# A change to a kernel

A Trainium2 kernel in Tile. Each change is traced through the code before it is run; then its result is given, and at the end why.

## The inputs

From the reference program:

~~~python
D_MODEL = 2048
BATCH = 1
SEQ = 256
DEPTH = 1
HEAD_DIM = 128
N_Q_HEADS = D_MODEL // HEAD_DIM
N_KV_HEADS = N_Q_HEADS // 4
Q_PER_KV = N_Q_HEADS // N_KV_HEADS
ATTN_WIDTH = N_Q_HEADS * HEAD_DIM
KV_WIDTH = N_KV_HEADS * HEAD_DIM
AXIS_ROPE_DIM = HEAD_DIM // 2
ROPE_THETA = 10000.0
Q_BLOCK = 128
FOURIER_GROUPS = 8
FOURIER_GROUP_DIM = 128
FOURIER_WIDTH = FOURIER_GROUPS * FOURIER_GROUP_DIM
N_BRANCHES = 2
IN_WIDTH = ATTN_WIDTH + 2 * KV_WIDTH + FOURIER_WIDTH + N_BRANCHES * D_MODEL
SPLIT_POINTS = [ATTN_WIDTH, ATTN_WIDTH + KV_WIDTH, ATTN_WIDTH + 2 * KV_WIDTH,
                ATTN_WIDTH + 2 * KV_WIDTH + FOURIER_WIDTH]
D_FF = ((8 * D_MODEL // 3 + 255) // 256) * 256
MACARON_WEIGHT = 0.5
GRID_W = 64
EPS = 1e-6
kernel_name = "hybrid_gated_fnet_axial_gqa_macaron"
_drawn_inputs = setup_inputs
def setup_inputs(seed: int = 0) -> dict:
    key = jax.random.key(seed)
    ks = jax.random.split(key, 21)
    def w(k, shape, fan_in):
        return jax.random.normal(k, shape, jnp.float32) * (fan_in ** -0.5)
    def gain(k, shape):
        return 1.0 + 0.05 * jax.random.normal(k, shape, jnp.float32)
    L = DEPTH
    return {
        "x": jax.random.normal(ks[0], (BATCH, SEQ, D_MODEL), jnp.float32),
        "ffn1_pre_g": gain(ks[1], (L, D_MODEL)),
        "ffn1_w_gate": w(ks[2], (L, D_MODEL, D_FF), D_MODEL),
        "ffn1_w_up": w(ks[3], (L, D_MODEL, D_FF), D_MODEL),
        "ffn1_w_down": w(ks[4], (L, D_FF, D_MODEL), D_FF),
        "ffn1_post_g": gain(ks[5], (L, D_MODEL)),
        "mix_pre_g": gain(ks[6], (L, D_MODEL)),
        "w_in": w(ks[7], (L, D_MODEL, IN_WIDTH), D_MODEL),
        "b_gate": 0.1 * jax.random.normal(ks[8], (L, N_BRANCHES, D_MODEL), jnp.float32),
        "q_norm_g": gain(ks[9], (L, HEAD_DIM)),
        "k_norm_g": gain(ks[10], (L, HEAD_DIM)),
        "w_attn_o": w(ks[11], (L, ATTN_WIDTH, D_MODEL), ATTN_WIDTH),
        "w_fourier": w(ks[12], (L, FOURIER_WIDTH, D_MODEL), FOURIER_WIDTH),
        "w_out": w(ks[13], (L, D_MODEL, D_MODEL), D_MODEL),
        "mix_post_g": gain(ks[14], (L, D_MODEL)),
        "ffn2_pre_g": gain(ks[15], (L, D_MODEL)),
        "ffn2_w_gate": w(ks[16], (L, D_MODEL, D_FF), D_MODEL),
        "ffn2_w_up": w(ks[17], (L, D_MODEL, D_FF), D_MODEL),
        "ffn2_w_down": w(ks[18], (L, D_FF, D_MODEL), D_FF),
        "ffn2_post_g": gain(ks[19], (L, D_MODEL)),
    }
def setup_inputs(seed=0):
    import zlib
    import numpy as np
    out = dict(_drawn_inputs(seed))
    spreads = {}
    factors = {'q_norm_g': 8.0, 'k_norm_g': 8.0, 'ffn2_post_g': 3.685}
    for name, (base, spread) in spreads.items():
        noise = np.random.default_rng([zlib.crc32(name.encode()), seed]).standard_normal(out[name].shape)
        drawn = base * np.exp(spread * noise) if base else spread * noise
        out[name] = __import__('jax').numpy.asarray(drawn.astype(out[name].dtype))
    for name, factor in factors.items():
        out[name] = (out[name] * factor).astype(out[name].dtype)
    return out
~~~

## The kernel

This version passes the check below. Parts that the changes do not touch are left out, as marked.

~~~python
import math
from contextlib import ExitStack
import numpy as np
import concourse.bass as bass
import concourse.tile as tile
from concourse import mybir
from concourse._compat import with_exitstack
F32 = mybir.dt.float32
F32R = mybir.dt.float32r
BF16 = mybir.dt.bfloat16
I32 = mybir.dt.int32
AF = mybir.ActivationFunctionType
ALU = mybir.AluOpType
AX = mybir.AxisListType
P = 128
D = 2048
S = 256
NT = S // P
KD = D // P
F = 5632
NB = 512
CK = 4
CW = CK * NB
HD = 128
NH = 16
NKV = 4
GROUPS = 8
GH = GROUPS // 2
HW = 64
OW = GH * (HW - 1)
PO = 2 * (HW - 1)
NS = 2 * GH
EW = OW + NS
NYR = 72
EPS = 1e-6
QSCALE = HD ** -0.5
WP = 2
RAW_BUFS = 5
RING = 6
RING_B8 = 2
RAW_B8 = (0, 2, 4, 6)
SPARE = (None, None, "chunk", "u")
SPARE_NEXT = ("b8", None, None, None)
B8 = 12
PLAIN = 2
BY_SEVEN = (0, 1, 2, 4, 5, 6)
CH = 3
WARM = 8
F_AHEAD = 4
BY_POOL = ()
@with_exitstack
def encoder_layer(
    ctx: ExitStack,
    tc: tile.TileContext,
    x, xgT,
    f1_gate, f1_up, f1_gu, f1_down, f1_post,
    mix_pre, w_in, w_f, b_gate, q_g, k_g, w_ao, w_fo, w_fn, w_out, mix_post,
    f2_pre, f2_gate, f2_up, f2_gu, f2_down, f2_post,
    rope_cos, rope_sin, dft_pos, dft_ch, dft_ones, dft_mid, ident_in,
    out,
):
    nc = tc.nc
    pool = lambda name, bufs, **k: ctx.enter_context(tc.tile_pool(name=name, bufs=bufs, **k))
    const = pool("const", 1)
    wraw = pool("wraw", RAW_BUFS)
    wring = pool("wring", RING)
    b8 = pool("b8", B8)
    chunk = pool("chunk", CH)
    wk = pool("wk", 8)
    xpool = pool("xpool", 3)
    sm = pool("sm", 8)
    pmm = pool("pmm", 5, space=bass.MemoryType.PSUM)
    ptr = pool("ptr", 3, space=bass.MemoryType.PSUM)
    V, A, T = nc.vector, nc.scalar, nc.tensor
    def load(dst, src):
        nc.sync.dma_start(dst, src)
    def big(name, dt=F32, shape=None):
        return b8.tile(shape or [P, D], dt, tag="b8", name=name)
    def work(name, shape=None):
        return wk.tile(shape or [P, NB], F32, tag="wk", name=name)
    def workr(name, shape=None):
        return wk.tile(shape or [P, NB], F32R, tag="wk", name=name)
    def small(name, n):
        if n < 4:
            return sm.tile([P, n], F32, tag="sm" + str(n), name=name)
        return sm.tile([P, 5], F32, tag="sm5", name=name)[:, 0:n]
    latest = {}
    def split(hi, lo, src):
        a = A.activation(hi, src, AF.Copy)
        v = V.tensor_tensor(out=lo, in0=src, in1=hi.bitcast(F32), op=ALU.subtract)
        latest["A"], latest["V"] = a.ins, v.ins
    def mm3(ps, lh, ll, rh, rl, first, last, onto=False):
        T.matmul(ps, lh, rh, start=first, stop=False, skip_group_check=onto)
        T.matmul(ps, lh, rl, start=False, stop=False, skip_group_check=onto)
        return T.matmul(ps, ll, rh, start=False, stop=last, skip_group_check=onto)
    ident = const.tile([P, P], F32, name="ident")
    def piece(src, k0, n, pools=None):
        shape, part = [P, WP, NB], slice(0, n)
        raw = wraw.tile(shape, F32, tag="raw", name="raw")[:, part, :]
        load(raw, src.rearrange("p (k c) -> p k c", k=CK)[:, k0:k0 + n, :])
        pl, th, tl = pools or (wring, "hi", "lo")
        hi = pl.tile(shape, F32R, tag=th, name="whi")[:, part, :]
        lo = pl.tile(shape, F32R, tag=tl, name="wlo")[:, part, :]
        split(hi, lo, raw)
        return [(hi[:, k, :], lo[:, k, :]) for k in range(n)]
    def pieces(src, spare=None):
        whole = {}
        def part(k0):
            if spare in (None, "chunk"):
                return piece(src, k0, WP, (chunk, "ch_hi", "ch_lo") if spare else None)
            if not whole:
                for c in ("h", "l"):
                    shape = [P, CK, NB]
                    whole[c] = big("w" + c, F32R, shape)
            raw = wraw.tile([P, WP, NB], F32, tag="raw", name="raw")
            load(raw[:], src.rearrange("p (k c) -> p k c", k=CK)[:, k0:k0 + WP, :])
            hi, lo = (whole[c][:, k0:k0 + WP, :] for c in "hl")
            split(hi, lo, raw[:])
            return [(hi[:, j, :], lo[:, j, :]) for j in range(WP)]
        return [lambda k0=k0: part(k0) for k0 in range(0, CK, WP)]
    def weights(src, spare=None):
        return [t for load_part in pieces(src, spare) for t in load_part()]
    def rsqrt_steps(ssq, n, inv, name, mult=1.0, pre=None):
        up = (8.0 / 3.0 / mult) ** 2
        a, y, t, w, q, z, t2, w2, r = (small(name + c, n) for c in "aytwqzuvr")
        i = sm.tile([P, n], I32, tag="smi" + str(n), name=name + "i")
        if pre is None:
            yield r, V.tensor_scalar(out=a[:], in0=ssq, scalar1=inv * up, scalar2=EPS * up, op0=ALU.mult, op1=ALU.add)
        else:
            yield r, V.scalar_tensor_tensor(out=a[:], in0=ssq, scalar=inv * up, in1=pre, op0=ALU.mult, op1=ALU.add)
        yield r, V.tensor_scalar(out=i[:], in0=a[:].bitcast(I32), scalar1=1, scalar2=None, op0=ALU.logical_shift_right)
        yield r, V.tensor_scalar(out=y[:].bitcast(I32), in0=i[:], scalar1=-1.0, scalar2=float(0x5F3759DF),
                                 op0=ALU.mult, op1=ALU.add)
        yield r, V.tensor_tensor(out=t[:], in0=y[:], in1=y[:], op=ALU.mult)
        yield r, V.tensor_tensor(out=w[:], in0=t[:], in1=a[:], op=ALU.mult)
        yield r, V.scalar_tensor_tensor(out=q[:], in0=w[:], scalar=-10.0 / 3.0, in1=w[:], op0=ALU.add, op1=ALU.mult)
        yield r, V.scalar_tensor_tensor(out=z[:], in0=q[:], scalar=5.0, in1=y[:], op0=ALU.add, op1=ALU.mult)
        yield r, V.tensor_tensor(out=t2[:], in0=z[:], in1=z[:], op=ALU.mult)
        yield r, V.scalar_tensor_tensor(out=w2[:], in0=t2[:], scalar=-0.5 * 9.0 / 64.0, in1=a[:],
                                        op0=ALU.mult, op1=ALU.mult)
        yield r, V.scalar_tensor_tensor(out=r[:], in0=w2[:], scalar=1.5, in1=z[:], op0=ALU.add, op1=ALU.mult)
    def rsqrt(*args, **kw):
        for r, _ in rsqrt_steps(*args, **kw):
            pass
        return r
    def transpose4(src, hi_dst, lo_dst):
        pt = ptr.tile([P, 4, P], F32, tag="tr", name="pt")
        for j in range(4):
            T.transpose(pt[:, j, :], src[:, j * P:(j + 1) * P], ident[:])
        split(hi_dst, lo_dst, pt[:])
    def new_chunk(name):
        return (chunk.tile([P, 4, S], F32R, tag="ch_hi", name=name + "h"),
                chunk.tile([P, 4, S], F32R, tag="ch_lo", name=name + "l"))
    def new_u(t):
        return tuple(big(f"u{c}{t}", F32R, [P, KD, P]) for c in "hl")
    def col_block(u, w, nb, between=(), at=()):
        at = list(at)
        ps = [pmm.tile([P, NB], F32, tag="mm", name="pc") for _ in range(NT)]
        step = KD / (len(between) + 1)
        done = 0
        for kg in range(KD // CK):
            wt = weights(w[nb, kg])
            for k in range(CK):
                kk = kg * CK + k
                while at and kk >= at[0][0]:
                    with tc.issue_after(mm.ins):
                        at.pop(0)[1]()
                if done < len(between) and kk >= (done + 1) * step:
                    if between[done]:
                        with tc.issue_after(mm.ins):
                            between[done]()
                    done += 1
# ... lines 173 to 175 left out
    def row_part(ch, wt, t, cb, y, first=False, part=slice(0, NB), onto=False):
        ps = pmm.tile([P, NB], F32, tag="mm", name="pr")[:, part]
        ts = slice(t * P, (t + 1) * P)
        dst = cbs(y[t], cb)[:, part]
        if onto:
            A.activation(ps, dst, AF.Copy)
        for k in range(CK):
            mm = mm3(ps, ch[0][:, k, ts], ch[1][:, k, ts], *(w[:, part] for w in wt[k]), not onto and k == 0, k == CK - 1, onto)
        if onto:
            return mm, ps
        if first:
            A.activation(dst, ps, AF.Copy)
        else:
            V.tensor_tensor(out=dst, in0=ps, in1=dst, op=ALU.add)
        return mm
    def row_block(ch, w, rb, y, first, between=(), inside={}):
        for cb in range(D // NB):
            wt = weights(w[rb, cb])
            if cb < len(between) and between[cb]:
                with tc.issue_after(mm.ins):
                    between[cb]()
            for t in range(NT):
                if (cb, t) in inside:
                    with tc.issue_after(mm.ins):
                        inside[cb, t]()
                mm = row_part(ch, wt, t, cb, y, first)
    def row_blocks(chs, w, rb, y, between=()):
        for cb in range(D // NB):
            if cb < len(between) and between[cb]:
                with tc.issue_after(mm.ins):
                    between[cb]()
            ps = [pmm.tile([P, NB], F32, tag="mm", name="pr") for _ in range(NT)]
            for i, ch in enumerate(chs):
                wt = weights(w[rb + i, cb])
                for t in range(NT):
                    ts = slice(t * P, (t + 1) * P)
                    for k in range(CK):
                        mm = mm3(ps[t][:], ch[0][:, k, ts], ch[1][:, k, ts], *wt[k],
                                 i == 0 and k == 0, i == len(chs) - 1 and k == CK - 1)
            for t in range(NT):
                A.activation(cbs(y[t], cb), ps[t][:], AF.Copy)
    def last_rows(ch, w, rb, y, norm, nxt=None, w_next=None):
        ws = [weights(w[rb, cb], spare=SPARE[cb]) for cb in range(D // NB)]
        def row(t, cb):
            mm, ps = row_part(ch, ws[cb], t, cb, y, onto=True)
            norm.block(t, cb, ps)
            return mm
        if nxt is None:
            for t in range(NT):
                for i, (lo, n) in enumerate(norm.parts):
                    cb, part = lo // NB, slice(lo % NB, lo % NB + n)
                    _, ps = row_part(ch, ws[cb], t, cb, y, part=part, onto=True)
                    norm.block(t, i, ps)
                norm.sums(t)
                norm.scale(t)
                for i in range(len(norm.parts)):
                    norm.add(t, i)
            return None
        parts = [pieces(w_next[kg], SPARE_NEXT[kg]) for kg in range(KD // CK)]
        wn = [part() for part in parts[0]]
        for cb in range(D // NB):
            row(0, cb)
        norm.sums(0)
        def give(t, *bs):
            for b in bs:
                norm.add(t, b)
            for b in bs:
                nxt.times(t, b)
        def turn_behind(mm, t, *bs):
            with tc.issue_after(mm.ins):
                for b in bs:
                    nxt.turn(t, b)
        ps = [pmm.tile([P, NB], F32, tag="mm", name="pc") for _ in range(NT)]
        def col(t, kg):
            for k in range(kg * CK, kg * CK + CK):
                hi, lo = wn[k // WP][k % WP]
                mm = mm3(ps[t][:], nxt.u[t][0][:, k, :], nxt.u[t][1][:, k, :], hi, lo, k == 0, k == KD - 1)
            return mm
        def more(kg, i):
            wn.append(parts[kg][i]())
        with tc.manual_schedule(engines={mybir.EngineType.DVE}):
            more(1, 0)
            norm.scale(0)
            row(1, 0)
            give(0, 0)
# ... lines 261 to 265 left out
            mm = row(1, 3)
            more(1, 1)
            turn_behind(mm, 0, 1, 2)
            mm = col(0, 0)
            more(2, 0)
            norm.sums(1)
            nxt.squares(0)
            def in_chain():
                yield
                more(2, 1)
                yield
                yield
                turn_behind(mm, 0, 3)
            norm.scale(1, beside=in_chain())
            col(0, 1)
            more(3, 0)
            give(1, 0)
            more(3, 1)
            mm = col(0, 2)
            turn_behind(mm, 1, 0)
# ... lines 286 to 294 left out
    def bcast(src, name):
        g = big(name)
        load(g[:], src.partition_broadcast(P))
        return g
    def cbs(a, cb):
        return a[:, cb * NB:(cb + 1) * NB]
    class PostNorm:
        def __init__(self, y, h, g_post, half, store=None):
            self.y, self.h, self.g, self.half, self.store = y, h, g_post, half, store
            ends = [0, 512, 1024, 1536, 1792, D] if store else range(0, D + 1, NB)
            self.parts = [(a, b - a) for a, b in zip(ends, ends[1:])]
            self.ssq = [small(f"ssq{t}", len(self.parts)) for t in range(NT)]
            self.pre, self.c = {}, {}
        def part(self, a, i):
            lo, n = self.parts[i]
            return a[:, lo:lo + n]
        def block(self, t, i, ps):
            y = self.part(self.y[t], i)
            junk = work("junk", [P, self.parts[i][1]])
            sq = A.activation(junk[:], ps, AF.Square, accum_out=self.ssq[t][:, i:i + 1])
            if self.store:
                A.activation(y, ps, AF.Copy)
                nc.gpsimd.tensor_tensor(out=y, in0=y, in1=self.part(self.g, i), op=ALU.mult)
                return
            m = V.tensor_tensor(out=y, in0=ps, in1=self.part(self.g, i), op=ALU.mult)
            tc.add_manual_dep(m.ins, sq.ins.name, mybir.DependencyInfo(mybir.DependencyClass.Sync, mybir.DependencyReason.DATA),
                              reason="one reader of a PSUM bank at a time")
        def sums(self, t):
            up = (8.0 / 3.0 / self.half) ** 2
            tot = small("tot", 1)
            V.tensor_reduce(out=tot[:], in_=self.ssq[t][:, 0:len(self.parts) - 1], axis=AX.X, op=ALU.add)
            self.pre[t] = small("pre", 1)
            V.tensor_scalar(out=self.pre[t][:], in0=tot[:], scalar1=up / D, scalar2=EPS * up, op0=ALU.mult, op1=ALU.add)
        def scale(self, t, beside=()):
            beside = iter(beside)
            last = self.ssq[t][:, len(self.parts) - 1:len(self.parts)]
            for self.c[t], _ in rsqrt_steps(last, 1, 1.0 / D, "c", self.half, pre=self.pre[t][:]):
                next(beside, None)
            for _ in beside:
                pass
        def add(self, t, i):
            h = self.part(self.h[t], i)
            V.scalar_tensor_tensor(out=h, in0=self.part(self.y[t], i), scalar=self.c[t][:, 0:1], in1=h,
                                   op0=ALU.mult, op1=ALU.add)
            if self.store:
                self.store(t, *self.parts[i])
    class NextInput:
        def __init__(self, y, h, g_pre):
            self.y, self.h, self.g = y, h, g_pre
            self.u, self.rs, self.ssq = {}, {}, {}
        def times(self, t, b):
            eng = nc.gpsimd if (t, b) in BY_POOL else V
            eng.tensor_tensor(out=cbs(self.y[t], b), in0=cbs(self.h[t], b), in1=cbs(self.g, b), op=ALU.mult)
        def turn(self, t, b):
            if t not in self.u:
                self.u[t] = new_u(t)
            bs = slice(4 * b, 4 * b + 4)
            transpose4(cbs(self.y[t], b), self.u[t][0][:, bs, :], self.u[t][1][:, bs, :])
        def finish(self):
            self.squares(1)
            for _ in zip(self.root(0), self.root(1)):
                pass
        def squares(self, t):
            self.ssq[t] = small("ssn", 4)
            for b in range(4):
                junk = work("junk")
                A.activation(junk[:], cbs(self.h[t], b), AF.Square, accum_out=self.ssq[t][:, b:b + 1])
        def root(self, t):
            tot = small("tot", 1)
            yield V.tensor_reduce(out=tot[:], in_=self.ssq[t][:], axis=AX.X, op=ALU.add)
            for self.rs[t], _ in rsqrt_steps(tot[:], 1, 1.0 / D, f"r{t}"):
                yield
    class Forms:
        def __init__(self, u, rs):
            self.u, self.rs, self.seven, self.plain = u, rs, {}, {}
            self.rooms, self.used, self.size, self.full = [], 0, 0, 0
        def put(self, src):
            out, n = [], src.shape[1]
            while len(out) < n:
                if self.used == self.size:
# ... lines 375 to 377 left out
                    else:
                        rest = xpool.tile([P, 4, P], F32R, tag="xt", name="frest")
                        self.rooms, self.used, self.size = [rest[:, 0:2, :], rest[:, 2:4, :]], 0, 2
                a = len(out)
                m = min(n - a, self.size - self.used)
                hi, lo = (r[:, self.used:self.used + m, :] for r in self.rooms)
                split(hi, lo, src[:, a:a + m, :])
                out += [(hi[:, i, :], lo[:, i, :]) for i in range(m)]
                self.used += m
            return out
        def rows(self):
            pt = ptr.tile([P, NT, P], F32, tag="tr", name="pt")
            for t in range(NT):
                b = work("b", [P, P])
                V.tensor_scalar(out=b[:], in0=ident[:], scalar1=0.0, scalar2=self.rs[t][:, 0:1], op0=ALU.mult, op1=ALU.add)
                T.transpose(pt[:, t, :], b[:], ident[:])
            self.r = work("r", [P, S])
            A.activation(self.r[:], pt[:].rearrange("p t c -> p (t c)"), AF.Copy)
        def chunk(self, kg):
            ks = slice(kg * CK, (kg + 1) * CK)
            a = chunk.tile([P, CK, S], F32, tag="ch_hi", name="un")
            for t in range(NT):
                V.tensor_tensor(out=a[:, :, t * P:(t + 1) * P], in0=self.u[t][0][:, ks, :].bitcast(F32),
                                in1=self.u[t][1][:, ks, :].bitcast(F32), op=ALU.add)
            V.tensor_tensor(out=a[:], in0=a[:], in1=self.r[:].unsqueeze(1).to_broadcast([P, CK, S]), op=ALU.mult)
            for q in range(CK // 2):
                pair = kg * CK // 2 + q
                if pair in BY_SEVEN:
                    f = chunk.tile([P, 7, P], F32, tag="ch_lo", name="sf")
                    k0, k1 = 2 * q, 2 * q + 1
                    a11, a12, a21, a22 = a[:, k0, 0:P], a[:, k1, 0:P], a[:, k0, P:S], a[:, k1, P:S]
                    A.activation(f[:, 0:2, :], a[:, k0:k1 + 1, 0:P], AF.Copy)
                    A.activation(f[:, 2, :], a22, AF.Copy, scale=-1.0)
                    V.tensor_tensor(out=f[:, 3, :], in0=a21, in1=a22, op=ALU.add)
                    V.tensor_tensor(out=f[:, 4, :], in0=f[:, 3, :], in1=a11, op=ALU.subtract)
                    V.tensor_tensor(out=f[:, 5, :], in0=a11, in1=a21, op=ALU.subtract)
                    V.tensor_tensor(out=f[:, 6, :], in0=a12, in1=f[:, 4, :], op=ALU.subtract)
                    self.seven[pair] = self.put(f[:])
                else:
                    four = self.put(a[:, 2 * q:2 * q + 2, :].rearrange("p k (t c) -> p (k t) c", t=NT))
                    for i in range(2):
                        self.plain[2 * pair + i] = four[NT * i:NT * i + NT]
    turn = {"n": 0, "more": False}
    def ring(src):
        n = src.shape[1]
        i = turn["n"] = (turn["n"] + 1) % (RING + RING_B8)
        if turn["more"] and i % 4 == 1:
            both = big("w2", F32R, [P, 2, WP, NB])
            hi, lo = both[:, 0], both[:, 1]
        else:
            hi = wring.tile([P, WP, NB], F32R, tag="hi", name="whi")
            lo = wring.tile([P, WP, NB], F32R, tag="lo", name="wlo")
        split(hi[:, 0:n, :], lo[:, 0:n, :], src)
        return [(hi[:, i, :], lo[:, i, :]) for i in range(n)]
    def raw_piece(src, i):
        raw = wraw.tile([P, WP, NB], F32, tag="raw", name="raw")
        load(raw[:], src.rearrange("p (i k c) -> p i k c", k=WP, c=NB)[:, i])
        return raw
    class Line:
        def __init__(self):
            self.queue, self.held = [], False
        def feed(self, ready, use, *then, hold=False):
            while len(self.queue) >= RING + RING_B8 * turn["more"]:
                self.next()
            self.queue.append([ready, use, then, hold])
            if not self.held:
                self.prepare()
        def prepare(self):
            for step in self.queue:
                if step[0]:
                    weights, step[0] = step[0](), None
                    step[1] = lambda use=step[1], weights=weights: use(weights)
        def next(self):
            if self.queue[0][0]:
                self.prepare()
            _, use, then, self.held = self.queue.pop(0)
            use()
            for work_ in then:
                work_()
        def end(self):
            while self.queue:
                self.next()
    def swiglu(line, forms, w, hs):
        ps, begun, x = {}, set(), {}
        def mul(n, a, b, last=False):
            if n not in ps:
                ps[n] = ptr.tile([P, NB], F32, tag="tr", name="pc") if n in ("p5", "p7", "p1") else                     pmm.tile([P, NB], F32, tag="mm", name="pc")
            mm3(ps[n][:], *a, *b, n not in begun, last)
            begun.add(n)
        def raw(pair, i):
            return raw_piece(w[pair // 2], pair % 2 * 2 + i)
        def plain(pair, i, *then, hold=False):
            def use(b):
                for t in range(NT):
                    for j in range(2):
                        k = 2 * pair + j
                        mul("gu"[i] + str(t), forms.plain[k][t], b[j], k == KD - 1)
            line.feed(lambda: ring(raw(pair, i)[:]), use, *then, hold=hold)
        def minus(out, a, b):
            V.tensor_tensor(out=out, in0=a, in1=b, op=ALU.subtract)
        def add(out, a, b):
            if out not in x:
                x[out] = work(out)
            V.tensor_tensor(out=x[out][:], in0=ps[a][:], in1=x[b][:], op=ALU.add)
        def copy():
            x["x1"] = work("x1")
            A.activation(x["x1"][:], ps["p1"][:], AF.Copy)
        def silu(t):
            g = x["x" + "13"[t]]
            A.activation(g[:], g[:], AF.Silu)
        def times(t):
            g, up = x["x" + "13"[t]], x["x" + "25"[t]]
            V.tensor_tensor(out=up[:], in0=up[:], in1=g[:], op=ALU.mult)
            hs.append(up)
        def seven(pair, between=None, *then):
            a11, a12, na22, s1, s2, s3, s4 = forms.seven[pair]
            end = pair == BY_SEVEN[-1]
            h = {}
            def first():
                t = chunk.tile([P, WP, NB], F32, tag=("ch_hi", "ch_lo")[BY_SEVEN.index(pair) % 2], name="t13")
                if turn["more"] and pair in RAW_B8:
                    four = big("raw4", F32, [P, 2 * WP, NB])
                    load(four[:], w[pair // 2].rearrange("p (i k c) -> p i k c", i=2, c=NB)[:, pair % 2])
                    ra, rb = four[:, 0:WP, :], four[:, WP:, :]
                    minus(t[:], four[:, 1:3, :], ra)
                else:
                    ra, rb = raw(pair, 0), raw(pair, 1)
                    minus(t[:, 0, :], ra[:, 1, :], ra[:, 0, :])
                    minus(t[:, 1, :], rb[:, 0, :], ra[:, 1, :])
                h.update(ra=ra, rb=rb, t=t)
                b = ring(rb[:])
                minus(ra[:, 1, :], rb[:, 0, :], t[:, 0, :])
                return b
            def second():
                b = ring(h["t"][:])
                minus(h["t"][:, 0, :], h["ra"][:, 1, :], h["rb"][:, 1, :])
                return b
            def two(n, a, m, b, last):
                def use(ws):
                    mul(n, a, ws[0], last)
                    mul(m, b, ws[1], last)
                return use
            line.feed(first, two("u0", s4, "g0", a12, False))
            line.feed(second, two("p5", s1, "p7", s3, end), hold=end)
            if between:
                between()
            line.feed(lambda: ring(h["ra"][:]), two("p1", a11, "p6", s2, end), *then[0:2], hold=end)
            line.feed(lambda: ring(h["t"][:, 0:1, :]), lambda ws: mul("g1", na22, ws[0]), *then[2:], hold=end)
        sums = [copy, lambda: add("x2", "p6", "x1"), lambda: add("x3", "p7", "x2"), lambda: add("x2", "p5", "x2"),
                lambda: add("x5", "p5", "x3")]
        gates = [lambda: add("x1", "g0", "x1"), lambda: add("x3", "g1", "x3"), lambda: silu(0), lambda: silu(1)]
        ups = [lambda: add("x2", "u0", "x2"), lambda: times(0), lambda: add("x5", "u1", "x5"), lambda: times(1)]
        for kg in range(KD // CK):
            a, b = 2 * kg, 2 * kg + 1
            if kg == KD // CK - 1:
                seven(a, None, *sums)
                plain(b, 0, *gates, hold=True)
                plain(b, 1, *ups)
            elif b in BY_SEVEN:
                seven(a)
                seven(b)
            else:
                seven(a, lambda: plain(b, 0))
                plain(b, 1)
    def row_line(line, ch, w, rb, y, way, ahead):
        rooms = {(0, 0): (ptr, "tr"), (1, 0): (ptr, "tr"), (1, 1): (ptr, "tr")} if way != "set" else {}
        for cb in range(D // NB):
            ps = []
            def use(b, i, cb=cb, ps=ps):
                if i == 0:
                    if cb in ahead:
                        ahead[cb]()
                    for t in range(NT):
                        pool, tag = rooms.get((cb, t), (pmm, "mm"))
                        ps.append(pool.tile([P, NB], F32, tag=tag, name="pr"))
                for t in range(NT):
                    for j in range(WP):
                        k = i * WP + j
                        mm3(ps[t][:], ch[0][:, k, t * P:(t + 1) * P], ch[1][:, k, t * P:(t + 1) * P], *b[j],
                            k == 0, k == CK - 1)
            def out(t, cb=cb, ps=ps):
                dst = cbs(y[t], cb)
                if way == "set":
                    A.activation(dst, ps[t][:], AF.Copy)
                elif way == "dma":
                    part = work("part")
                    A.activation(part[:], ps[t][:], AF.Copy)
                    nc.gpsimd.dma_start(dst, part[:], accum_op=ALU.add)
                else:
                    V.tensor_tensor(out=dst, in0=ps[t][:], in1=dst, op=ALU.add)
            for i in range(CK // WP):
                line.feed(lambda i=i, cb=cb: ring(raw_piece(w[rb, cb], i)[:]), lambda b, i=i, use=use: use(b, i),
                          *([lambda t=t, out=out: out(t) for t in range(NT)] if i == CK // WP - 1 else []))
    def ffn(u, rs, wg, wu, wgu, wd, yname, tail, gate0, w_next=None, early=()):
        nblk = F // NB
        forms = Forms(u, rs)
        def turn_h(ch, hs):
            for t in range(NT):
                ts = slice(t * P, (t + 1) * P)
                transpose4(hs[t], ch[0][:, :, ts], ch[1][:, :, ts])
        chs = []
        for f in range(PLAIN):
            if f == 0:
                pg = gate0()
                pu = col_block(u, wu, 0, between=early)
            else:
                pg = col_block(u, wg, f, between=[forms.rows, lambda: forms.chunk(0), lambda: forms.chunk(1)])
                pu = col_block(u, wu, f, between=[lambda: forms.chunk(2)])
            hs = []
            for t in range(NT):
                sg = work("sg")
                A.activation(sg[:], pg[t][:], AF.Silu, scale=rs[t][:, 0:1])
                h = work("h")
                V.scalar_tensor_tensor(out=h[:], in0=pu[t][:], scalar=rs[t][:, 0:1], in1=sg[:],
                                       op0=ALU.mult, op1=ALU.mult)
                hs.append(h)
            chs.append(new_chunk("hT"))
            if f == 0:
                turn_h(chs[0], hs)
        y = [big(yname + str(t)) for t in range(NT)]
        line = Line()
        with tc.manual_schedule(engines={mybir.EngineType.DVE, mybir.EngineType.Activation, mybir.EngineType.PE}):
            for f in range(PLAIN, nblk + 1):
                if f == nblk:
                    norm, nxt = tail(y)
                def ahead(hs=hs, f=f):
                    chs.append(new_chunk("hT")) if f > PLAIN else None
                    turn_h(chs[-1], hs)
                before = {D // NB - 1: ahead}
                if f == PLAIN:
                    before[0] = lambda: forms.chunk(KD // CK - 1)
                way = "set" if f == PLAIN else "dma" if f < nblk else "add"
                row_line(line, chs[-1] if f > PLAIN else chs[0], wd, f - 2, y, way, before)
                if f < nblk:
                    hs = []
                    turn["more"] = f < nblk - 1
                    swiglu(line, forms, wgu[f - PLAIN], hs)
            line.end()
        return last_rows(chs[-1], wd, nblk - 1, y, norm, nxt, w_next), nxt
    warm = small("warm", 1)
    V.memset(warm[:], 0.0)
    A.activation(warm[:], warm[:], AF.Silu)
    zero = wk.tile([P, NB], BF16, tag="wk", name="zero")
    V.memset(zero[:], 0.0)
    idle = [pmm.tile([P, NB], F32, tag="mm", name="idle") for _ in range(5)]
    for i in range(WARM):
        T.matmul(idle[i % 5][:], zero[:, 0:P], zero[:], start=True, stop=True)
    u = [new_u(t) for t in range(NT)]
    h, rs = {}, {}
    def gate0():
        ps = [pmm.tile([P, NB], F32, tag="mm", name="pc") for _ in range(NT)]
        for kk, n in [(0, 1), (1, 1)] + [(k, 2) for k in range(2, KD, 2)]:
            wt = piece(f1_gate[0, kk // CK], kk % CK, n)
            xt = xpool.tile([P, 2, S + 1], F32, tag="xt", name="xt")[:, 0:n, :]
            load(xt, xgT[:, kk:kk + n, :])
            xv = xt[:, :, 0:S].rearrange("p k (t c) -> p k t c", t=NT)
            for k in range(n):
                for t in range(NT):
                    uh, ul = u[t][0][:, kk + k, :], u[t][1][:, kk + k, :]
                    A.activation(uh, xv[:, k, t, :], AF.Copy, scale=xt[:, k, S:S + 1])
                    V.scalar_tensor_tensor(out=ul, in0=xv[:, k, t, :], scalar=xt[:, k, S:S + 1],
                                           in1=uh.bitcast(F32), op0=ALU.mult, op1=ALU.subtract)
                    mm3(ps[t][:], uh, ul, *wt[k], kk + k == 0, kk + k == KD - 1)
            if kk == 8:
                load(ident[:], ident_in)
        return ps
    def root_of_x(t):
        xt = big(f"x{t}")
        load(xt[:], x[t * P:(t + 1) * P, :])
        junk = big("junk8")
        ssq = small("ssx", 1)
        A.activation(junk[:], xt[:], AF.Square, accum_out=ssq[:])
        rs[t] = rsqrt(ssq[:], 1, 1.0 / D, f"r{t}")
    def tail(y):
        for t in range(NT):
            h[t] = big(f"h{t}")
            load(h[t][:], x[t * P:(t + 1) * P, :])
        g_post, g_pre = bcast(f1_post, "gpost1"), bcast(mix_pre, "gpre1")
        return PostNorm(y, h, g_post, 0.5), NextInput(y, h, g_pre)
    pk, nxt = ffn(u, rs, f1_gate, f1_up, f1_gu, f1_down, "y", tail, gate0, w_in[4],
                  early=[lambda t=t: root_of_x(t) for t in range(NT)])
    u, rs = nxt.u, nxt.rs
    spill = [nc.dram_tensor(f"h_spill{t}", [P, D], F32, kind="Internal").ap() for t in range(NT)]
    for t in range(NT):
# ... lines 662 to 669 left out
    def tables():
        for nm, g in (("q", gq), ("k", gk)):
            gc = const.tile([P, NT, HD], F32, name="gc" + nm)
            gs = const.tile([P, NT, HD], F32, name="gs" + nm)
# ... lines 674 to 682 left out
    def norm_rope(ps, nm, t):
# ... lines 684 to 690 left out
        V.tensor_scalar(out=r[:], in0=r[:], scalar1=rs[t][:, 0:1], scalar2=None, op0=ALU.mult)
        for j, c in enumerate(heads):
            A.activation(q[:, c], ps[t][:, c], AF.Copy, scale=r[:, j:j + 1])
        q3 = q[:].rearrange("p (j c) -> p j c", j=4)
        o = work("o")
        V.tensor_tensor(out=o[:].rearrange("p (j c) -> p j c", j=4), in0=q3,
                        in1=gc[:, t, :].unsqueeze(1).to_broadcast([P, 4, HD]), op=ALU.mult)
# ... lines 698 to 703 left out
        V.tensor_tensor(out=o[:], in0=o[:], in1=tmp[:], op=ALU.add)
# ... lines 705 to 708 left out
    o0 = const.tile([P, KD], F32, name="o0")
    dcol = const.tile([P, GROUPS // 2 + 1], F32, name="dcol")
    def fold_tokens(b):
        a, e, o = work("ua"), work("ue"), work("uo")
        A.activation(a[:], cbs(nxt.y[0], b), AF.Copy, scale=rs[0][:, 0:1])
        for dst, op in ((e, ALU.add), (o, ALU.subtract)):
            V.scalar_tensor_tensor(out=dst[:], in0=cbs(nxt.y[1], b), scalar=rs[1][:, 0:1], in1=a[:], op0=ALU.mult, op1=op)
        bs = slice(4 * b, 4 * b + 4)
        for n, src in enumerate((e, o)):
            pt = ptr.tile([P, 4, P], F32, tag="tr", name="pt")
            for j in range(4):
                T.transpose(pt[:, j, :], src[:, j * P:(j + 1) * P], ident[:])
            split(ueo[n][0][:, bs, :], ueo[n][1][:, bs, :], pt[:])
            if n == 1:
                A.activation(o0[:, bs], pt[:, :, 0], AF.Copy, scale=-1.0 / math.sqrt(S * P))
    def turn_k(t):
        ts = slice(t * P, (t + 1) * P)
        transpose4(kro[t], kT[:, 0, :, ts], kT[:, 1, :, ts])
    def constant(src, n):
        raw = work("draw", [P, n])
        load(raw[:], src)
        return raw
    WE, WO = P + 2, P
    dps = const.tile([P, 2, WE + WO], F32R, name="dps")
    split(dps[:, 0, :], dps[:, 1, :], constant(dft_pos, WE + WO)[:])
    dcs = const.tile([P, 2, 2 * P], F32R, name="dcs")
    split(dcs[:, 0, :], dcs[:, 1, :], constant(dft_ch, 2 * P)[:])
    odd = const.tile([P, WE], F32R, name="odd")
    A.activation(odd[:], constant(dft_ones[:, 0:WE], WE)[:], AF.Copy)
    first = const.tile([P, P], F32R, name="first")
    A.activation(first[:], constant(dft_ones[:, WE:WE + P], P)[:], AF.Copy)
    alt = xpool.tile([P, GROUPS // 2, NYR], F32R, tag="xt", name="alt")
    A.activation(alt[:].rearrange("p a b -> p (a b)"), constant(dft_ones[:, WE + P:], GROUPS // 2 * NYR)[:], AF.Copy)
    mid = xpool.tile([NS, 2 * P + 2 * NYR], F32R, tag="xt", name="mid")
    mraw = work("mraw", [NS, 2 * P + 2 * NYR])
    load(mraw[:], dft_mid)
    A.activation(mid[:], mraw[:], AF.Copy)
    fs, fraw = [], {}
    z2 = xpool.tile([P, 2, EW], F32, tag="xt", name="zs")
    zs = [z2[:, b, :] for b in range(2)]
    pfold = {}
    def add_on_the_way(dst, src):
        nc.gpsimd.dma_start(dst, src, accum_op=ALU.add)
    def load_f(k):
        raw = chunk.tile([P, 2, NB], F32, tag=("ch_hi", "ch_lo")[k % 2], name="fraw")
        src = w_f[k].rearrange("p (b c) -> p b c", b=2)
        load(raw[:], src)
        add_on_the_way(raw[:, :, 0:OW], src[:, :, EW:NB])
        fraw[k] = raw
    def fold_f(k):
        if k == 0:
            pfold[0] = pmm.tile([P, NB], F32, tag="mm", name="pe")
            pfold[1] = ptr.tile([P, NB], F32, tag="tr", name="pe")
        if k + F_AHEAD < KD:
            load_f(k + F_AHEAD)
        raw = fraw.pop(k)
        with tc.issue_after(latest["V"]):
            V.scalar_tensor_tensor(out=raw[:, :, EW:NB], in0=raw[:, :, EW:NB], scalar=-2.0, in1=raw[:, :, 0:OW],
                                   op0=ALU.mult, op1=ALU.add)
        hi = wring.tile([P, 2, NB], F32R, tag="hi", name="whi")
        lo = wring.tile([P, 2, NB], F32R, tag="lo", name="wlo")
        split(hi[:], lo[:], raw[:])
        e, o = slice(0, EW), slice(EW, NB)
        for b in range(2):
            mm = mm3(pfold[b][:, e], ueo[0][0][:, k, :], ueo[0][1][:, k, :], hi[:, b, e], lo[:, b, e], k == 0, False)
            with tc.issue_after(mm.ins):
                mm3(pfold[b][:, o], ueo[1][0][:, k, :], ueo[1][1][:, k, :], hi[:, b, o], lo[:, b, o], False, k == KD - 1)
        with tc.issue_after(latest["V"]):
            if k == 0:
                V.tensor_scalar(out=z2[:], in0=raw[:, :, e], scalar1=o0[:, k:k + 1], scalar2=None, op0=ALU.mult)
            else:
                V.scalar_tensor_tensor(out=z2[:], in0=raw[:, :, e], scalar=o0[:, k:k + 1], in1=z2[:],
                                       op0=ALU.mult, op1=ALU.add)
        if k == KD - 1:
            fs.extend(chunk.tile([P, 2, NB], F32R, tag="ch_" + c, name="f" + c[0]) for c in ("hi", "lo"))
            for b in range(2):
                split(fs[0][:, b, :], fs[1][:, b, :], pfold[b][:])
    folds = list(range(KD))
    def folds_at(n):
        now = [folds.pop(0) for _ in range(n)]
        return [(1 + i * KD // n, lambda k=k: fold_f(k)) for i, k in enumerate(now)]
    foT = []
    def fourier_positions(b):
        zh, zl = workr("zh", [P, EW]), workr("zl", [P, EW])
        split(zh[:], zl[:], zs[b])
        pa = ptr.tile([P, NB], F32, tag="tr", name="pa")
# ... lines 795 to 803 left out
        po = ptr.tile([P, NB], F32, tag="tr", name="pa")
# ... lines 805 to 814 left out
    def fourier_channels(b, i, a):
        (ah, al), (oh, ol) = a
        j = 2 * b + i
        if j == 0:
            foT.append(new_chunk("foT"))
            pmid[0] = ptr.tile([P, NB], F32, tag="tr", name="pn")
        pb = ptr.tile([P, NB], F32, tag="tr", name="pb")
# ... lines 822 to 840 left out
    mids = const.tile([NYR, P], F32R, name="mids")
    def fourier_parts():
        held = {}
        def positions(b):
            held[b] = fourier_positions(b)
        return [lambda: positions(0), lambda: fourier_channels(0, 0, held[0]), lambda: fourier_channels(0, 1, held[0]),
                lambda: positions(1), lambda: fourier_channels(1, 0, held[1]), lambda: fourier_channels(1, 1, held[1])]
    def turn_q(ch, q, t):
        ts = slice(t * P, (t + 1) * P)
        transpose4(q[t], ch[0][:, :, ts], ch[1][:, :, ts])
    def attn_scores(j, ch, t, ps):
# ... lines 852 to 854 left out
        for hh in range(2):
            sc = ptr.tile([P, 2, S], F32, tag="tr", name="sc")
# ... lines 857 to 872 left out
    def attn_parts(j, ps, ch):
        held, po = [], {}
        def turn_p(hh, i):
            pt = ptr.tile([P, NT, S], F32, tag="tr", name="pt")
            for kt in range(NT):
                for t in range(NT):
                    T.transpose(pt[:, kt, t * P:(t + 1) * P], ps[t, hh][:, i, kt * P:(kt + 1) * P], ident[:])
            ph, pl = workr("ph", [P, NT, S]), workr("pl", [P, NT, S])
            split(ph[:], pl[:], pt[:])
            return ph, pl
        def values(hh, i, ph, pl):
            if i == 0:
                po[hh] = ptr.tile([P, 2, S], F32, tag="tr", name="po")
            js = slice(j * HD, (j + 1) * HD)
            for kt in range(NT):
                mm3(po[hh][:, i, :], vs[:, 0, kt, js], vs[:, 1, kt, js], ph[:, kt, :], pl[:, kt, :], kt == 0, kt == NT - 1)
            if i == 1:
                split(ch[0][:, 2 * hh:2 * hh + 2, :], ch[1][:, 2 * hh:2 * hh + 2, :], po[hh][:])
        def part(n):
            new = turn_p(*divmod(n, 2)) if n < 4 else None
            if n > 0:
                values(*divmod(n - 1, 2), *held.pop())
            held.append(new)
        return [lambda n=n: part(n) for n in range(5)]
    def gate(nb, dst, cb, between=(), at=()):
        ps = col_block(u, w_in, nb, between=between, at=at)
        bg = work("bg")
        load(bg[:], b_gate[:, (nb - 6) * NB:(nb - 5) * NB].partition_broadcast(P))
        for t in range(NT):
            z = work("z")
            V.scalar_tensor_tensor(out=z[:], in0=ps[t][:], scalar=rs[t][:, 0:1], in1=bg[:], op0=ALU.mult, op1=ALU.add)
            A.activation(cbs(dst[t], cb), z[:], AF.Sigmoid)
    ready = {}
    def fourier_weights(cb):
        acc = xpool.tile([P, NB], F32, tag="xt", name="acc")
        nraw, wn = xpool.tile([P, NB], F32, tag="xt", name="nraw"), workr("wn")
        load(nraw[0:NYR, :], w_fn[cb])
        A.activation(wn[0:NYR, :], nraw[0:NYR, :], AF.Copy)
        V.tensor_tensor(out=wn[32:40, :], in0=nraw[32:40, :], in1=wn[32:40, :].bitcast(F32), op=ALU.subtract)
        forms = []
        for j in range(4):
            raw = wraw.tile([P, 2, NB], F32, tag="raw", name="raw")
# ... lines 915 to 918 left out
            hi = wring.tile([P, 2, NB], F32R, tag="hi", name="whi")
            lo = wring.tile([P, 2, NB], F32R, tag="lo", name="wlo")
# ... lines 921 to 928 left out
    def fourier_out(cb):
        acc, nraw, wn, forms = ready.pop(cb)
        pe, po = (pmm.tile([P, NB], F32, tag="mm", name="pf") for _ in range(2))
        for j, (hi, lo) in enumerate(forms):
# ... lines 933 to 935 left out
        V.scalar_tensor_tensor(out=acc[g, :], in0=nraw[g, :], scalar=dcol[g, 4:5], in1=acc[g, :], op0=ALU.mult, op1=ALU.add)
# ... lines 937 to 960 left out
    gate(11, mB, 1, at=folds_at(4), between=[lambda t=t: qs.append(norm_rope(pq, "q", t)) for t in range(NT)])
    gate(12, mB, 2, at=folds_at(4), between=[lambda t=t: turn_k(t) for t in range(NT)])
    gate(13, mB, 3, at=folds_at(4))
    yA, zA = ([big(f"{n}{t}") for t in range(NT)] for n in ("yA", "zA"))
    mT = []
    def merged(cb):
        mT.append(new_chunk("mT"))
        for t in range(NT):
            m = work("m")
            V.tensor_tensor(out=m[:], in0=cbs(yA[t], cb), in1=cbs(zA[t], cb), op=ALU.mult)
            V.tensor_tensor(out=m[:], in0=m[:], in1=cbs(mB[t], cb), op=ALU.add)
            ts = slice(t * P, (t + 1) * P)
            transpose4(m, mT[cb][0][:, :, ts], mT[cb][1][:, :, ts])
    oT = {}
    for j in range(4):
        ps, qT = {}, new_chunk("qT")
# ... lines 977 to 1004 left out
    norm, nxt = PostNorm(y, h2, g_post, 1.0), NextInput(y, h2, g_pre)
# ... lines 1006 to 1010 left out
    spill2 = [nc.dram_tensor(f"h2_spill{t}", [P, D], F32, kind="Internal").ap() for t in range(NT)]
    h3 = {}
    def finish():
        nxt.finish()
        for t in range(NT):
            load(spill2[t], h2[t][:])
    def store(t, lo, n):
        nc.sync.dma_start(out[t * P:(t + 1) * P, lo:lo + n], h3[t][:, lo:lo + n])
    def tail(y):
        for t in range(NT):
            h3[t] = big(f"h3{t}")
            load(h3[t][:], spill2[t])
        return PostNorm(y, h3, bcast(f2_post, "gpost3"), 0.5, store), None
    ffn(nxt.u, nxt.rs, f2_gate, f2_up, f2_gu, f2_down, "yf", tail, lambda: pg, early=[finish])
_OUTS = [((S, D), "float32")]
def _constants():
# ... lines 1027 to 1029 left out
    col = np.tile(np.arange(64, dtype=f32), rows)
# ... lines 1031 to 1057 left out
        for at in (0, 32, 64):
# ... lines 1059 to 1069 left out
def _mirror(a):
    return np.concatenate([a[:P + 1], a[:P:-1]], 0)
def _f_parts(w):
    w = w.reshape(KD, P, 2, GH, P)
    lead = w.shape[:3]
    parts = [w[..., 1:HW].reshape(*lead, -1), w[..., 0], w[..., HW], w[..., :HW:-1].reshape(*lead, -1)]
    return np.ascontiguousarray(np.concatenate(parts, -1)).reshape(KD, P, 2 * NB)
def _fo_parts(w):
    w = w.reshape(GROUPS // 2, 2, P, D // NB, NB)
    mirror = np.concatenate([np.zeros_like(w[:, :, 0:1]), w[:, :, :HW:-1]], 2)
    a = np.stack([w[:, :, 0:HW], mirror], 0).reshape(2, GROUPS // 2, P, D // NB, NB)
    a = np.ascontiguousarray(a.transpose(3, 1, 2, 0, 4)).reshape(D // NB, GROUPS // 2, P, 2 * NB)
    n = np.zeros((D // NB, NYR, NB), w.dtype)
    mid = w[:, :, HW].reshape(GROUPS, D // NB, NB).transpose(1, 0, 2)
    for at in (0, 32, 64):
        n[:, at:at + GROUPS] = mid
    return a, n
def _cols(w):
    k, n = w.shape
    return np.ascontiguousarray(
        w.reshape(k // (CK * P), CK, P, n // NB, NB).transpose(3, 0, 2, 1, 4)).reshape(n // NB, k // (CK * P), P, CW)
def _pairs(g, u):
    cut = lambda w: w[:, PLAIN * NB:].reshape(KD // 2, 2, P, -1, NB).transpose(3, 0, 1, 2, 4)
    g, u = cut(g), cut(u)
    out = np.stack([g[:, :, 0], g[:, :, 1], u[:, :, 0], u[:, :, 1]], 3)
    for q in BY_SEVEN:
        out[:, q] = np.stack([g[:, q, 0], u[:, q, 0], u[:, q, 1], g[:, q, 1]], 2)
    out = out.reshape(-1, KD // CK, 2, P, 4 * NB).transpose(0, 1, 3, 2, 4)
    return np.ascontiguousarray(out).reshape(-1, KD // CK, P, 2 * CW)
def _rows(w):
    k, n = w.shape
    return np.ascontiguousarray(
        w.reshape(k // (CK * P), CK, P, n // NB, NB).transpose(0, 3, 2, 1, 4)).reshape(k // (CK * P), n // NB, P, CW)
def kernel(**inputs):
# ... lines 1104 to 1133 left out
    for name, a in arrays.items():
        feeds["in_" + name] = a
        args[name] = nc.dram_tensor("in_" + name, a.shape, mybir.dt.from_np(a.dtype), kind="ExternalInput").ap()
    args["out"] = nc.dram_tensor("out_0_dram", (S, D), F32, kind="ExternalOutput").ap()
# ... lines 1138 to 1142 left out
~~~

## The check

Each version is built for the chip and then run in the instruction-level simulator with its race detector on. The run must end, and the outputs must be finite and agree with the reference within bounds. A version can fail by a data race, a semaphore race, a deadlock, NaN or inf, wrong values, a read of memory that it has not written, or a refusal by the build. The simulator fills memory that was never written with NaN and refuses most reads of bytes that still belong to an earlier tile. Tile gives a tile its slot at its first write; tiles of one tag take their slots in the order in which the code first writes them, while other ready work may be reordered; a deadlock over slots is found when the kernel is built.

## Change 1, to the kernel above

~~~diff
--- before.py
+++ after.py
@@ -47,7 +47,7 @@
 CH = 3
 WARM = 8
 F_AHEAD = 4
-BY_POOL = ()
+BY_POOL = ((0, 1), (1, 0))
 @with_exitstack
 def encoder_layer(
     ctx: ExitStack,
@@ -343,8 +343,7 @@
             self.y, self.h, self.g = y, h, g_pre
             self.u, self.rs, self.ssq = {}, {}, {}
         def times(self, t, b):
-            eng = nc.gpsimd if (t, b) in BY_POOL else V
-            eng.tensor_tensor(out=cbs(self.y[t], b), in0=cbs(self.h[t], b), in1=cbs(self.g, b), op=ALU.mult)
+            V.tensor_tensor(out=cbs(self.y[t], b), in0=cbs(self.h[t], b), in1=cbs(self.g, b), op=ALU.mult)
         def turn(self, t, b):
             if t not in self.u:
                 self.u[t] = new_u(t)
@@ -418,7 +417,8 @@
                     for i in range(2):
                         self.plain[2 * pair + i] = four[NT * i:NT * i + NT]
     turn = {"n": 0, "more": False}
-    def ring(src):
+    late = []
+    def ring(src, later=False):
         n = src.shape[1]
         i = turn["n"] = (turn["n"] + 1) % (RING + RING_B8)
         if turn["more"] and i % 4 == 1:
@@ -427,8 +427,18 @@
         else:
             hi = wring.tile([P, WP, NB], F32R, tag="hi", name="whi")
             lo = wring.tile([P, WP, NB], F32R, tag="lo", name="wlo")
-        split(hi[:, 0:n, :], lo[:, 0:n, :], src)
+        if later:
+            A.activation(hi[:], src, AF.Copy)
+            late.append((lo, src, hi))
+        else:
+            split(hi[:, 0:n, :], lo[:, 0:n, :], src)
         return [(hi[:, i, :], lo[:, i, :]) for i in range(n)]
+    def low_parts(after):
+        while late:
+            lo, src, hi = late.pop(0)
+            op = nc.gpsimd.tensor_tensor(out=lo[:], in0=src, in1=hi[:].bitcast(F32), op=ALU.subtract)
+            tc.add_manual_dep(op.ins, after.name, mybir.DependencyInfo(mybir.DependencyClass.Sync, mybir.DependencyReason.DATA),
+                              reason="beside sums that read PSUM")
     def raw_piece(src, i):
         raw = wraw.tile([P, WP, NB], F32, tag="raw", name="raw")
         load(raw[:], src.rearrange("p (i k c) -> p i k c", k=WP, c=NB)[:, i])
@@ -478,7 +488,7 @@
         def add(out, a, b):
             if out not in x:
                 x[out] = work(out)
-            V.tensor_tensor(out=x[out][:], in0=ps[a][:], in1=x[b][:], op=ALU.add)
+            return V.tensor_tensor(out=x[out][:], in0=ps[a][:], in1=x[b][:], op=ALU.add).ins
         def copy():
             x["x1"] = work("x1")
             A.activation(x["x1"][:], ps["p1"][:], AF.Copy)
@@ -523,7 +533,7 @@
                 between()
             line.feed(lambda: ring(h["ra"][:]), two("p1", a11, "p6", s2, end), *then[0:2], hold=end)
             line.feed(lambda: ring(h["t"][:, 0:1, :]), lambda ws: mul("g1", na22, ws[0]), *then[2:], hold=end)
-        sums = [copy, lambda: add("x2", "p6", "x1"), lambda: add("x3", "p7", "x2"), lambda: add("x2", "p5", "x2"),
+        sums = [copy, lambda: low_parts(add("x2", "p6", "x1")), lambda: add("x3", "p7", "x2"), lambda: add("x2", "p5", "x2"),
                 lambda: add("x5", "p5", "x3")]
         gates = [lambda: add("x1", "g0", "x1"), lambda: add("x3", "g1", "x3"), lambda: silu(0), lambda: silu(1)]
         ups = [lambda: add("x2", "u0", "x2"), lambda: times(0), lambda: add("x5", "u1", "x5"), lambda: times(1)]
@@ -566,7 +576,8 @@
                 else:
                     V.tensor_tensor(out=dst, in0=ps[t][:], in1=dst, op=ALU.add)
             for i in range(CK // WP):
-                line.feed(lambda i=i, cb=cb: ring(raw_piece(w[rb, cb], i)[:]), lambda b, i=i, use=use: use(b, i),
+                line.feed(lambda i=i, cb=cb: ring(raw_piece(w[rb, cb], i)[:], later=way != "set" and (cb, i) in BY_POOL),
+                          lambda b, i=i, use=use: use(b, i),
                           *([lambda t=t, out=out: out(t) for t in range(NT)] if i == CK // WP - 1 else []))
     def ffn(u, rs, wg, wu, wgu, wd, yname, tail, gate0, w_next=None, early=()):
         nblk = F // NB
@@ -596,23 +607,26 @@
                 turn_h(chs[0], hs)
         y = [big(yname + str(t)) for t in range(NT)]
         line = Line()
+        end = []
         with tc.manual_schedule(engines={mybir.EngineType.DVE, mybir.EngineType.Activation, mybir.EngineType.PE}):
             for f in range(PLAIN, nblk + 1):
-                if f == nblk:
-                    norm, nxt = tail(y)
                 def ahead(hs=hs, f=f):
                     chs.append(new_chunk("hT")) if f > PLAIN else None
                     turn_h(chs[-1], hs)
                 before = {D // NB - 1: ahead}
+                if f == nblk:
+                    before[1] = lambda: end.extend(tail(y))
                 if f == PLAIN:
                     before[0] = lambda: forms.chunk(KD // CK - 1)
+                turn["more"] = PLAIN <= f - 1 < nblk - 1
                 way = "set" if f == PLAIN else "dma" if f < nblk else "add"
                 row_line(line, chs[-1] if f > PLAIN else chs[0], wd, f - 2, y, way, before)
                 if f < nblk:
                     hs = []
-                    turn["more"] = f < nblk - 1
+                    turn["more"] = True
                     swiglu(line, forms, wgu[f - PLAIN], hs)
             line.end()
+        norm, nxt = end
         return last_rows(chs[-1], wd, nblk - 1, y, norm, nxt, w_next), nxt
     warm = small("warm", 1)
     V.memset(warm[:], 0.0)
~~~

### Trace

1. The diff, hunk by hunk.
   - `BY_POOL` becomes ((0,1),(1,0)); the pairs now mean (cb, i) of a row piece.
   - `NextInput.times` always uses `V`. The old set was empty, so nothing changes there.
   - `ring(src, later=False)` and `late`: with `later` only `hi` is written, by ACT, and `(lo, src, hi)` goes into `late`. Tags `hi`/`lo` of `wring` (6 slots each) or `b8`.
   - `low_parts(after)`: drains `late` with GpSimd subtracts into `lo`, each with a manual dependency on `after`.
   - `add` returns its instruction.
   - `sums[1]` calls `low_parts` on the "x2" add.
   - `row_line` passes `later=way != "set" and (cb, i) in BY_POOL`.
   - `ffn`: `tail(y)` moves into `before[1]`; `turn["more"]` is set before `row_line` and is True in every `swiglu`.

2. `times`. The engine was always `V` with an empty set. The same three SBUF operands are used, so it is equivalent.

3. Legality of the Pool subtract. `nc.gpsimd.tensor_tensor(out=lo[:], in0=src, in1=hi[:].bitcast(F32), ...)` takes `src` from a `wraw` tile and `hi`/`lo` from `wring` or `b8`. All three are SBUF. The Trainium skill's PSUM page bars GpSimd only from PSUM, so the operands are legal. Pieces marked later are `raw_piece(...)[:]` with n = WP = 2, so full `hi[:]` and `lo[:]` match `src` in shape.

4. Who calls `low_parts`? Only `sums[1]`. `sums` is passed as `seven(a, None, *sums)` at kg = 3, for pair 6. In `seven`, `*then[0:2]` sits on the third feed, so `copy` and then `low_parts(add("x2","p6","x1"))` run when 6.third is popped. That is once per `swiglu`, at that pop and nowhere else. Question: is each late piece prepared before that pop, and used after it?

5. Values of `turn["more"]`. F // NB = 5632 // 512 = 11 = nblk; PLAIN = 2; f runs 2..11. Before `row_line`: f = 2 gives 2 <= 1, False; f = 3 gives 2 <= 2 < 10, True; f = 10 gives 9 < 10, True; f = 11 gives 10 < 10, False. Each `swiglu` (f = 2..10) runs with True. The queue limit is `RING + RING_B8 * more`: 8 when True, 6 when False.

6. First trip with late pieces, f = 3. `swiglu` at f = 2 ends with 8 queued items: 5.third, 5.fourth, 6.first, 6.second, 6.third, 6.fourth, p0, p1. Holds are set on 6.second, 6.third, 6.fourth and p0.
   - Feed r00: pops 5.third; `held` False, r00 prepared.
   - Feed r01: pops 5.fourth; r01 prepared, late = [r01].
   - Feed r10: pops 6.first (no hold); r10 prepared, late = [r01, r10].
   - Feed r11: pops 6.second; `held` True; r11 not prepared.
   - Feed r20: pops 6.third; runs its matmuls, `copy`, the x2 add, and `low_parts` writes both `lo` tiles.
   - Feeds r21, r30 and r31 pop 6.fourth, p0 and p1.
   r00 and r01 are used only after that, so both `lo` writes precede their matmul reads in code order. This trip is sound.

7. Order of first writes for tag `lo` in that trip. Between preparing r01 and the pop of 6.third the only other `ring` call is r10's, also late, since r11 waits on `held`. The two deferred writes come in list order, and no younger `lo` overtakes them. If the turn gives `b8` (i % 4 == 1 with more True), `hi` and `lo` are halves of one `big("w2")`; both are written in time as well. Middle trips, f = 4..10, have the same limit and the same 8-item tail, so they repeat step 6.

8. Last trip, f = 11. `way` is "add", so `way != "set"` holds and r01 and r10 are marked later. The limit is 6 now, while `swiglu` at f = 10 left 8 items in the queue.
   - Feed r00: `while len(self.queue) >= 6` pops 5.third, 5.fourth and 6.first, leaving 5. `held` False; r00 is appended and prepared.
   - Feed r01: pops 6.second, so `held` is True; r01 is appended and not prepared.
   - Feed r10: pops 6.third. `low_parts` runs with `late` empty, and its `while late` does nothing. r10 is appended, not prepared.
   - Feed r11: pops 6.fourth, held. Feed r20: pops p0, held.
   - Feed r21: pops p1, whose hold is False. r21 is appended and `prepare` runs over the queue: r01 and r10 write `hi` and put `lo` into `late`; r11, r20 and r21 split at once.

9. Is there another drain before r01 is used? Feed r30 meets 6 items and pops r00. Feed r31 pops r01, whose `use` calls `mm3(ps[t][:], ..., *b[j], ...)`; the second matmul, `T.matmul(ps, lh, rl, ...)`, reads `lo` of r01. The loop over f ends at nblk and `if f < nblk` skips `swiglu`, so no further `sums` is fed in this `ffn`. `line.end()` then uses r10 in the same state. No printed line between the preparation and the reads writes these two `lo` tiles. `split` is the other branch of `if later`, so it does not cover them.

10. What the matmul then reads. The two `lo` tiles have no first write before the read. In the first `ffn` they stay in `late`, and the closest call of `low_parts` is in the second `ffn`'s f = 2 `swiglu`, far after the read and with old `src` tiles. The second `ffn`'s last trip leaves its own pair unwritten for good. Since f = 11 is reached statically, this is independent of scheduling.

11. The moved `tail(y)`. `before[1]` runs at the use of (cb 1, i 0) in f = 11, before `ps` tiles are taken, and `norm, nxt = end` follows `line.end()`, so both names are set. It loads `h` and the gains into `b8`. The `b8` total cannot be formed since part of `put` is left out. It comes after r01's use in any case.

12. The manual dependency `after` is the DVE add, issued before the Pool subtract in code, and the add reads `p6`, `x1`. Nothing it waits on depends on `lo` of r01 or r10, whose matmuls stand later in the PE order. No cycle shows in trips f = 3..10.

13. Weighing. Trips f = 3..10 work because 8 queue places let r01 and r10 be prepared before 6.third is popped. At f = 11 the six-place queue has them prepared after the only drain, and PE is made to read two `lo` tiles that nothing has written. That is certain on every schedule. NaN further on would be its consequence, and a stop at the unwritten read comes first. Forecast: failure by a read of never-written memory.

Verdict before the run: it reads memory that it has not written, or goes out of bounds (chance of passing: 3 in 100).

### Result

The version deadlocked.

~~~text
DeadlockException: Deadlock detected!
Tile whi_6369 (needed by I-6371, InstActivation from kernel.py::89) is waiting for a slot of tag 'hi' of pool 'wring' (bufs=6); all of that tag's slots are held by whi_5851, whi_5856, whi_6162, whi_6273, whi_6305, whi_6336.
Tile raw_6544 (needed by I-6545, InstDMACopy from kernel.py::76) is waiting for a slot of tag 'raw' (without tag= or offset=, a tile's tag is its name) of pool 'wraw' (bufs=5); all of that tag's slots are held by raw_5849, raw_5854, raw_6367, raw_6375, raw_6538.
Tile fraw_7221 (needed by I-7222, InstDMACopy from kernel.py::76) is waiting for a slot of tag 'ch_hi' of pool 'chunk' (bufs=3); all of that tag's slots are held by fraw_6782, fraw_6788, fraw_7107.
Tile fraw_7278 (needed by I-7279, InstDMACopy from kernel.py::76) is waiting for a slot of tag 'ch_lo' of pool 'chunk' (bufs=3); all of that tag's slots are held by fraw_6785, fraw_6791, fraw_7164.
If the tiles on a line above must be live at the same time, raise bufs= for their tag or give some of them another tag.
  line 1152, in kernel: with tile.TileContext(nc) as tc:
~~~

## Trying a fix

Steps 8 to 10 found it. `raw_5849`/`whi_5851` and `raw_5854`/`whi_5856` fit r01 and r10 of f = 11, prepared together. Their Pool subtract comes only in the second `ffn`, so two `hi` and two `raw` slots stay held. Trips without a following drain must split at once.

~~~diff
--- before.py
+++ after.py
@@ -577,5 +577,5 @@
                     V.tensor_tensor(out=dst, in0=ps[t][:], in1=dst, op=ALU.add)
             for i in range(CK // WP):
-                line.feed(lambda i=i, cb=cb: ring(raw_piece(w[rb, cb], i)[:], later=way != "set" and (cb, i) in BY_POOL),
+                line.feed(lambda i=i, cb=cb: ring(raw_piece(w[rb, cb], i)[:], later=way == "dma" and (cb, i) in BY_POOL),
                           lambda b, i=i, use=use: use(b, i),
                           *([lambda t=t, out=out: out(t) for t in range(NT)] if i == CK // WP - 1 else []))
~~~

Only f = 3 to 10 have `way` "dma", and there both late pieces are prepared before pair 6's third pop, so `late` is empty when f = 11 begins. The last trip splits at once and frees its slots. The eight middle trips keep the Pool subtracts. The remaining risk is the `b8` total around the moved `tail(y)`, partly left out, or a fault in the simulated run that the deadlock hid. Neither looks likely. Chance of passing: 80 in 100.

The patched version passed the check.

The run confirms that deferral only in f = 3 to 10 passes, with the moved `tail(y)`; no chip run. The patch cures the fault: the eight middle trips keep their Pool subtracts, and the last trip gives up its pair's. It serves both `ffn` calls. "Trips without a following drain must split at once" is too strong: a `low_parts` call before r01's use might also serve, untested. "Steps 8 to 10 found it" holds for the missing drain, not for the held slots.

## Why change 1 failed

A slot is free only after its tile's last use in the code, however far off that stands. The first `ffn`'s deferred subtracts read `src` and `hi` in the second `ffn` and wait there for the "x2" add. That add comes after `last_rows` and the mixer, which need those slots: a cycle. Before the change `split` wrote `lo` as soon as `hi` was written, so no `raw` or `hi` slot waited for a drain in a later `swiglu`.

The other four `hi` holders are likely `more(1, 0)`, `more(1, 1)`, `more(2, 0)` and `more(2, 1)`, and the piece that finds no slot is likely `more(3, 0)`; this rests partly on lines left out. The `fraw` waits follow, since `fold_f` also takes `hi` slots of `wring`. The slot rule rests on the code and the message.

On a chip. The build stops while the instructions are being ordered, so no program exists and nothing reaches a chip.

The trace in hindsight. Steps 8 and 9 found the right trip, pieces and missing drain. Step 10 placed the next drain rightly, "far after the read and with old `src` tiles", but went on only with the unwritten `lo`. It never asked what that far subtract does to the slots of the `src` and `hi` it reads, against `RAW_BUFS = 5` and `RING = 6`. `SPARE_NEXT` sends six pieces of `more` to `wring`, where the two held slots leave only four.

Step 12 looked for a cycle only in "trips f = 3..10", leaving out the trip just found faulty. Step 13 then ranked a run-time read first, though a slot deadlock is found at build.

The `lo` reads before any write are real in the code, but no run shows them. The patched version lacks them, since f = 11 splits every piece at once.

To carry over. When a change defers a read of a ring tile to a later drain, find the drain that serves the last trip's pieces, and count the slots their sources hold until then before ranking any run-time fault.
